# A change to a kernel

A Trainium2 kernel in Tile. Each change is traced through the code before it is run; then its result is given, and at the end why.

## The inputs

From the reference program:

~~~python
D_MODEL = 1024
BATCH = 1
SEQ = 512
DEPTH = 1
DEC_BATCH = 8
DEC_SEQ = 4
PAST_LEN = 1024
PAGE_SIZE = 128
A_HEADS = 8
A_HEAD_DIM = 64
A_WIDTH = A_HEADS * A_HEAD_DIM
B_HEADS = 4
B_KEY_DIM = 128
B_VAL_DIM = 128
B_KEY_WIDTH = B_HEADS * B_KEY_DIM
B_WIDTH = B_HEADS * B_VAL_DIM
MIX_WIDTH = A_WIDTH + B_WIDTH
PROJ_SPLITS = (A_WIDTH, A_WIDTH, A_WIDTH, B_KEY_WIDTH, B_KEY_WIDTH, B_WIDTH, B_WIDTH)
IN_WIDTH = 3 * A_WIDTH + 2 * B_KEY_WIDTH + 2 * B_WIDTH
MOBA_BLOCK = 256
MOBA_TOPK = 3
Q_CHUNK = 64
HG_CHUNK = 16
N_BUCKETS = 32
REL_MAX_DIST = 4096
D_FF = 2816
NORM_EPS = 1e-6
NEG_INF = -1e30
kernel_name = 'hymba_moba_hgrn2_macaron_step'
_drawn_inputs = setup_inputs
def setup_inputs(seed: int = 0) -> dict:
    key = jax.random.key(seed)
    ks = jax.random.split(key, 24)
    n_pages = PAST_LEN // PAGE_SIZE
    n_used = DEC_BATCH * n_pages
    n_phys = n_used + n_used // 4
    def nrm(k, shape, scale):
        return scale * jax.random.normal(k, shape, jnp.float32)
    def gain(k, shape):
        return 1.0 + 0.02 * jax.random.normal(k, shape, jnp.float32)
    page_table = jax.random.permutation(ks[5], n_phys)[:n_used].reshape(DEC_BATCH, n_pages).astype(jnp.int32)
    return {
        'x_prompt': nrm(ks[0], (BATCH, SEQ, D_MODEL), 1.0),
        'x_sample': nrm(ks[1], (DEC_BATCH, DEC_SEQ, D_MODEL), 1.0),
        'cache_k': nrm(ks[2], (DEPTH, n_phys, PAGE_SIZE, A_HEADS, A_HEAD_DIM), 1.0),
        'cache_v': nrm(ks[3], (DEPTH, n_phys, PAGE_SIZE, A_HEADS, A_HEAD_DIM), 1.0),
        'state_hgrn': nrm(ks[4], (DEPTH, DEC_BATCH, B_HEADS, B_KEY_DIM, B_VAL_DIM), 0.5),
        'page_table': page_table,
        'rel_bias_table': nrm(ks[6], (N_BUCKETS, A_HEADS), 0.5),
        'lb_logits': nrm(ks[7], (DEPTH + 1, B_KEY_WIDTH), 1.0),
        'ffn1_norm': gain(ks[8], (DEPTH, D_MODEL)),
        'ffn1_gate': nrm(ks[9], (DEPTH, D_MODEL, D_FF), D_MODEL ** -0.5),
        'ffn1_up': nrm(ks[10], (DEPTH, D_MODEL, D_FF), D_MODEL ** -0.5),
        'ffn1_down': nrm(ks[11], (DEPTH, D_FF, D_MODEL), D_FF ** -0.5),
        'mix_norm': gain(ks[12], (DEPTH, D_MODEL)),
        'w_in': nrm(ks[13], (DEPTH, D_MODEL, IN_WIDTH), D_MODEL ** -0.5),
        'q_norm': gain(ks[14], (DEPTH, A_HEAD_DIM)),
        'k_norm': gain(ks[15], (DEPTH, A_HEAD_DIM)),
        'hgrn_out_norm': gain(ks[16], (DEPTH, B_WIDTH)),
        'w_out': nrm(ks[17], (DEPTH, MIX_WIDTH, D_MODEL), MIX_WIDTH ** -0.5),
        'ffn2_norm': gain(ks[18], (DEPTH, D_MODEL)),
        'ffn2_gate': nrm(ks[19], (DEPTH, D_MODEL, D_FF), D_MODEL ** -0.5),
        'ffn2_up': nrm(ks[20], (DEPTH, D_MODEL, D_FF), D_MODEL ** -0.5),
        'ffn2_down': nrm(ks[21], (DEPTH, D_FF, D_MODEL), D_FF ** -0.5),
    }
def setup_inputs(seed=0):
    import zlib
    import numpy as np
    out = dict(_drawn_inputs(seed))
    spreads = {}
    factors = {'ffn1_norm': 6.325,
     'q_norm': 200.0,
     'k_norm': 26.833,
     'hgrn_out_norm': 159.987,
     'ffn2_norm': 26.22,
     'rel_bias_table': 57.36,
     'cache_k': 3.148,
     'cache_v': 3.152}
    for name, (base, spread) in spreads.items():
        noise = np.random.default_rng([zlib.crc32(name.encode()), seed]).standard_normal(out[name].shape)
        drawn = base * np.exp(spread * noise) if base else spread * noise
        out[name] = __import__('jax').numpy.asarray(drawn.astype(out[name].dtype))
    for name, factor in factors.items():
        out[name] = (out[name] * factor).astype(out[name].dtype)
    return out
~~~

## The kernel

This version passes the check below. Parts that the changes do not touch are left out, as marked.

~~~python
from contextlib import ExitStack, contextmanager
import numpy as np
import concourse.bacc as bacc
import concourse.bass as bass
import concourse.tile as tile
from concourse import mybir
from concourse.bass_utils import run_bass_kernel_spmd
F32 = mybir.dt.float32
F32R = mybir.dt.float32r
I32 = mybir.dt.int32
U8 = mybir.dt.uint8
AF = mybir.ActivationFunctionType
ALU = mybir.AluOpType
AX = mybir.AxisListType
PSUM = bass.MemoryType.PSUM
DRAM = bass.MemoryType.DRAM
D = 1024
KD = D // 128
SEQ = 512
DB = 8
DS = 4
NS = DB * DS
T = SEQ + NS
HT = T // 2
FF = 2816
NFF = FF // 128
FGROUPS = ((0, 8), (8, 8), (16, 6))
AW = 512
HEADS = 8
HD = 64
BH = 4
PAST = 1024
PAGE = 128
NPHYS = 80
EPS = 1e-6
NEG = -1e30
SCALE = HD ** -0.5
COLS = {"qa": 0, "ka": 512, "va": 1024, "qb": 1536, "fb": 2048, "ib": 2560, "gb": 3072}
BUCKET_STARTS = (16, 23, 32, 46, 64, 91, 128, 182, 256, 363, 512, 725, 1024)
RLEN = 1155
RTOP = 1027
RWIN = 639
MAGIC = 1597463007.0
NZ = 4
OVER = 0.0027
MANUAL = True
PRIO = {"head": 4, "prompt": 1, "rest": 2, "score": 0}
IN_ORDER = [(n, int(j)) for n, j in (x.split(":") for x in (
# ... lines 49 to 78 left out
class Engine:
    BASE = {"dve": 0.07, "act": 0.1, "pool": 0.15}
    ELEM = {"dve": 1.04e-3, "act": 0.83e-3, "pool": 2.0e-3}
    def __init__(self, order, part, real):
        self.order, self.part, self.real = order, part, real
    @staticmethod
    def tensors(args, kw):
        for x in list(args) + list(kw.values()):
            t = getattr(x, "tensor", x)
            if hasattr(t, "name") and hasattr(x, "shape"):
                yield t.name
    @staticmethod
    def free(ap):
        n = 1
        for d in ap.shape[1:]:
            n *= d
        return n
    def __getattr__(self, op):
        real = getattr(self.real, op)
        def call(*args, **kw):
            r = real(*args, **kw)
            names = list(self.tensors(args, kw))
            if op == "dma_start":
                self.order.dma(self.part, 4 * args[1].shape[0] * self.free(args[1]), names)
            elif op == "indirect_dma_start":
                self.order.dma(self.part, 4 * args[0].shape[0] * self.free(args[0]),
                               names + [args[3].ap.tensor.name], 1.0)
            else:
                self.order.spend(self.part, self.cost(op, args, kw), names, op)
            return r
# ... lines 109 to 124 left out
class Order:
    def __init__(self):
        self.free = dict.fromkeys(("pe", "dve", "act", "pool", "sp", "dma"), 0.0)
        self.written, self.touched, self.slots = {}, {}, {}
        self.t = 0.0
        self.count = 0
        self.chains = []
    def arrival(self, tile):
        self.t = max(self.t, self.written.get(tile.tensor.name, 0.0))
    def born(self, pool, tag, bufs, name):
        q = self.slots.setdefault((id(pool), tag), [])
        if len(q) == bufs:
            old = q.pop(0)
            self.written[name] = self.touched[name] = self.touched.get(old, 0.0)
        q.append(name)
    def start(self, part, names):
        s = self.free[part]
        for i, n in enumerate(names):
            t = self.touched.get(n, 0.0) if i == 0 else self.written.get(n, 0.0)
            s = max(s, t + 0.1)
        return s
    def spend(self, part, cost, names, op):
        if part == "pe":
            s = self.free[part]
            for n in names[1:]:
                s = max(s, self.written.get(n, 0.0) + 0.1)
            if names[0] not in self.open:
                s = max(s, self.touched.get(names[0], 0.0) + 0.1)
            self.open = {names[0]}
# ... lines 154 to 163 left out
    def dma(self, part, size, names, cost=0.06):
        s = self.start(part, names)
        self.free[part] = s + cost
        e = max(self.free["dma"], s + cost + 1.5) + size / 330e3
        self.free["dma"] = e
        for n in names:
            self.touched[n] = max(e, self.touched.get(n, 0.0))
        self.written[names[0]] = e + 0.3
    def spawn(self, gen, prio=0):
        self.count += 1
        c = {"gen": gen, "ready": self.t, "prio": prio, "wait": None, "n": self.count}
        self.chains.append(c)
    def step(self, c):
        self.t = c["ready"]
        try:
            c["wait"] = next(c["gen"])
        except StopIteration:
            self.chains.remove(c)
        c["ready"] = self.t
    def run(self, backbone):
        wait, done = None, False
        def able(c):
            return c["wait"] is None or c["wait"]()
        while not done or self.chains:
            now = self.free["pe"]
            ready = [c for c in self.chains if able(c)]
            due = [c for c in ready if c["ready"] <= now]
            if due:
                self.step(min(due, key=lambda c: (c["prio"], c["n"])))
            elif not done and (wait is None or wait()):
                self.t = 0.0
                try:
                    wait = next(backbone)
                except StopIteration:
                    done = True
            else:
                assert ready, "every chain waits for another"
                c = min(ready, key=lambda c: c["ready"])
                self.free["pe"] = max(now, c["ready"])
                self.step(c)
class Core:
    def __init__(self, nc, order):
        self.tensor = Engine(order, "pe", nc.tensor)
        self.vector = Engine(order, "dve", nc.vector)
        self.scalar = Engine(order, "act", nc.scalar)
        self.gpsimd = Engine(order, "pool", nc.gpsimd)
        self.sync = Engine(order, "sp", nc.sync)
        self.allow_non_contiguous_dma = nc.allow_non_contiguous_dma
class Build:
    def __init__(self, tc, a, o, ctx):
        self.tc, self.a, self.o, self.ctx = tc, a, o, ctx
        self.order = Order()
        self.nc = Core(tc.nc, self.order)
        self.n = self.nmm = self.nsm = 0
        self.px_kind = None
    def tl(self, pool, shape, tag, dt=F32, bufs=1):
        self.n += 1
        t = pool.tile(list(shape), dt, name=f"{tag}_{self.n}", tag=tag, bufs=bufs)
        self.order.born(pool, tag, bufs, t.name)
        return t
    def mm2(self):
        self.nmm += 1
        pool = self.px if self.px_kind == "mm" and self.nmm % 2 else self.ps
        return self.tl(pool, [128, 2, 512], "mm")
    def sm(self):
        self.nsm += 1
        if self.px_kind == "sm" and self.nsm % 3 == 0:
            return self.tl(self.px, [128, 512], "sm", bufs=2)
        return self.tl(self.ps, [128, 512], "sm", bufs=4)
    @contextmanager
    def psum_rest(self, kind):
        with self.tc.tile_pool(name="psum_" + kind, bufs=1, space=PSUM) as self.px:
            self.px_kind = kind
            yield
            self.px_kind = None
    @staticmethod
    def halves(x):
        return x.rearrange("p (h t) -> p h t", h=2)
    @staticmethod
    def tiles(x):
        return x.rearrange("p (i c) -> p i c", i=4)
    def weight_blocks(self):
        a, out = self.a, []
        def block(m, r0, nk, c0):
            out.append((m[r0:r0 + 128 * nk, c0:c0 + 128], nk))
        def ffn(p):
            for g0, ng in FGROUPS:
                for f in range(g0, g0 + ng):
                    block(a[p + "_gate"][0], 0, KD, 128 * f)
                    block(a[p + "_up"][0], 0, KD, 128 * f)
                for m in range(KD):
                    block(a[p + "_down"][0], 128 * g0, ng, 128 * m)
        ffn("ffn1")
        for n, j in IN_ORDER:
            block(a["w_in"][0], 0, KD, COLS[n] + 128 * j)
        for m in range(KD):
            block(a["w_out"][0], 0, KD, 128 * m)
        ffn("ffn2")
        return out
    def w_dma(self):
        if self.w_loaded < len(self.blocks):
            src, nk = self.blocks[self.w_loaded]
            raw = self.tl(self.wp, [128, 8, 128], "raw", bufs=2)
            self.nc.sync.dma_start(raw[:, :nk], src.rearrange("(k p) m -> p k m", p=128))
            self.w_raw.append((raw, nk))
            self.w_loaded += 1
    def w_split(self):
        if self.w_raw:
            nc = self.nc
            raw, nk = self.w_raw.pop(0)
            hi = self.tl(self.wp, [128, 8, 128], "whi", F32R, bufs=2)
            lo = self.tl(self.wp, [128, 8, 128], "wlo", F32R, bufs=2)
            nc.scalar.copy(hi[:, :nk], raw[:, :nk])
            nc.vector.tensor_tensor(lo[:, :nk], raw[:, :nk], hi[:, :nk].bitcast(F32), op=ALU.subtract)
            self.w_ready.append((hi, lo))
    def first_weights(self):
        nc = self.nc
        src, nk = self.blocks[self.w_loaded]
        self.w_loaded += 1
        raw = self.tl(self.wp, [128, 8, 128], "raw", bufs=2)
        hi = self.tl(self.wp, [128, 8, 128], "whi", F32R, bufs=2)
        lo = self.tl(self.wp, [128, 8, 128], "wlo", F32R, bufs=2)
        parts = [slice(i, i + nk // 2) for i in (0, nk // 2)]
        def load(i):
            nc.sync.dma_start(raw[:, parts[i]], src.rearrange("(k p) m -> p k m", p=128)[:, parts[i]])
        def split(i):
            k = parts[i]
            nc.scalar.copy(hi[:, k], raw[:, k])
            nc.vector.tensor_tensor(lo[:, k], raw[:, k], hi[:, k].bitcast(F32), op=ALU.subtract)
        return (hi, lo), load, split
    def next_w(self):
        if not self.w_ready:
            self.w_split()
            self.w_dma()
        w = self.w_ready.pop(0)
        if not self.w_ready:
            self.w_split()
        if len(self.w_raw) < 2:
            self.w_dma()
        return w
    def gemm_unit(self, ps, w, k, x, first, last):
        nc = self.nc
        (hi, lo), (xh, xl) = w, x
        for i, (ww, xx) in enumerate(((hi, xh), (hi, xl), (lo, xh))):
            for h in range(2):
                nc.tensor.matmul(ps[:, h, :HT], ww[:, k], xx[:, h * HT:(h + 1) * HT],
                                 start=first and i == 0, stop=last and i == 2)
    def gemm(self, ps, x, nk, order=None):
        w = self.next_w()
        ks = order or range(nk)
        for n, k in enumerate(ks):
            self.gemm_unit(ps, w, k, x[k], n == 0, n == nk - 1)
            yield
    def split_x(self, src, k, scale, pool=None):
        nc = self.nc
        hi = self.tl(pool or self.xp, [128, T], f"xh{k}", F32R)
        lo = self.tl(pool or self.xp, [128, T], f"xl{k}", F32R)
        if scale is None:
            nc.scalar.copy(hi, src)
            nc.vector.tensor_tensor(lo, src, hi.bitcast(F32), op=ALU.subtract)
        else:
            nc.scalar.activation(hi, src, AF.Identity, scale=scale)
            nc.vector.scalar_tensor_tensor(lo, src, scale, hi.bitcast(F32), op0=ALU.mult, op1=ALU.subtract)
        return hi, lo
    def rsqrt(self, src, scale, n, tag):
        nc = self.nc
        v = self.tl(self.sp, [128, n], "v_" + tag)
        nc.vector.tensor_scalar(v, src, scale, EPS, op0=ALU.mult, op1=ALU.add)
        yi = self.tl(self.sp, [128, n], "y_" + tag, I32, bufs=2)
        t = self.tl(self.sp, [128, n], "t_" + tag)
        nc.vector.tensor_scalar(yi, v.bitcast(I32), 1, None, op0=ALU.logical_shift_right)
        nc.vector.tensor_scalar(yi, yi, -1.0, MAGIC, op0=ALU.mult, op1=ALU.add)
        y = yi.bitcast(F32)
        for _ in range(3):
            nc.vector.tensor_tensor(t, y, y, op=ALU.mult)
# ... lines 339 to 342 left out
    def norm_add(self, m, x):
        nc = self.nc
        if m == 0:
            self.sq = self.tl(self.sp, [128, T], "sqsum")
            nc.scalar.activation(self.sq, x, AF.Square)
        else:
            s = self.tl(self.sp, [128, T], "sq1", bufs=2)
            nc.scalar.activation(s, x, AF.Square)
            (nc.vector if m == KD - 1 else nc.gpsimd).tensor_tensor(self.sq, self.sq, s, op=ALU.add)
    def norm(self):
# ... lines 353 to 355 left out
        pa, pb = self.sm(), self.sm()
        for i, t0 in enumerate(self.TOK0):
            p = pa[:, 128 * i:128 * i + 128] if i < 4 else pb[:, :128]
            nc.tensor.matmul(p, self.sq[:, t0:t0 + 128], self.ones, start=True, stop=True)
        v = self.tl(self.sp, [128, 5], "nv")
        nc.vector.tensor_copy(v[:, :4], self.tiles(pa)[:, :, 0])
# ... lines 362 to 365 left out
        for i in range(5):
            p = pa[:, 128 * i:128 * i + 128] if i < 4 else pb[:, :128]
            nc.tensor.matmul(p, r[:, i:i + 1].to_broadcast([128, 128]), self.ident, start=True, stop=True)
        R = self.tl(self.sp, [128, T], "R")
        nc.vector.tensor_copy(R[:, :SEQ], pa)
        nc.scalar.copy(R[:, SEQ:], pb[:, 96:128])
        self.R = R
    def have_R(self):
        return self.R is not None
    def hidden(self, pool, i, pg):
        nc = self.nc
# ... lines 377 to 381 left out
        def then(pu):
            h = self.tl(pool, [128, T], "t_h", bufs=2)
            nc.vector.tensor_tensor(self.halves(h), pu[:, :, :HT], self.halves(s), op=ALU.mult)
            hi = self.tl(pool, [128, T], f"hh{i}", F32R)
            lo = self.tl(pool, [128, T], f"hl{i}", F32R)
            nc.scalar.copy(hi, h)
            nc.vector.tensor_tensor(lo, h, hi.bitcast(F32), op=ALU.subtract)
            return hi, lo
        return then
    def ffn(self, pool, x, xg, done, first=None):
        nc = self.nc
        for g0, ng in FGROUPS:
            hs = []
            late = []
            for f in range(g0, g0 + ng):
                if f == 0 and first:
                    for tag, p in zip(("t_s", "t_h"), first):
                        d = self.tl(pool, [128, T], tag, bufs=2)
                        nc.scalar.copy(self.halves(d), p[:, :, :HT])
                        late.append(self.halves(d))
                    continue
                pg = self.mm2()
                yield from self.gemm(pg, xg, KD)
                if late or self.R is None:
                    pu = self.mm2()
                    yield from self.gemm(pu, xg, KD)
                    yield self.have_R
                    if late:
# ... lines 410 to 413 left out
                then = self.hidden(pool, f - g0, pg)
                pu = self.mm2()
                yield from self.gemm(pu, xg, KD)
                hs.append(then(pu))
            for m in range(KD):
                pd = self.mm2()
                yield from self.gemm(pd, hs, ng)
                nc.vector.scalar_tensor_tensor(self.halves(x[m]), pd[:, :, :HT], 0.5, self.halves(x[m]),
                                               op0=ALU.mult, op1=ALU.add)
                if g0 + ng == NFF:
                    done(m)
    def setup(self):
        nc, a, ctx, tc = self.nc, self.a, self.ctx, self.tc
        self.cp = ctx.enter_context(tc.tile_pool(name="const", bufs=1))
        self.sp = ctx.enter_context(tc.tile_pool(name="small", bufs=1))
        self.wp = ctx.enter_context(tc.tile_pool(name="weights", bufs=1))
        self.xp = ctx.enter_context(tc.tile_pool(name="xg", bufs=1))
        self.ps = ctx.enter_context(tc.tile_pool(name="psum", bufs=1, space=PSUM))
        self.dp = ctx.enter_context(tc.tile_pool(name="scratch", bufs=1, space=DRAM))
        fc = self.cp.tile([128, 142], F32, name="fc")
# ... lines 434 to 438 left out
        self.ones = self.cp.tile([128, 128], F32, name="ones")
        nc.vector.memset(self.ones, 1.0)
        self.gains = self.cp.tile([128, 3, KD], F32, name="gains")
    def small(self, rp):
        nc, a = self.nc, self.a
        loads = []
        def load(dst, src):
            loads.append((dst, src))
        self.lm = self.cp.tile([128, 7, 64], U8, name="lm")
        self.lmi = rp.tile([128, 7, 64], I32, name="lmi")
        load(self.lmi, a["lmask"].rearrange("p (l c) -> p l c", l=7))
        self.qkg = self.cp.tile([128, 2], F32, name="qkg")
        for i, n in enumerate(("k_norm", "q_norm")):
            for h in range(2):
                load(self.qkg[64 * h:64 * h + 64, i:i + 1], a[n].rearrange("l d -> d l"))
        self.gkrow = self.cp.tile([128, 2, HD], F32, name="gkrow")
# ... lines 455 to 457 left out
        self.hgain = self.cp.tile([128, BH], F32, name="hgain")
        load(self.hgain, a["hgrn_out_norm"].rearrange("l (h v) -> v (l h)", h=BH))
        self.lbl = self.cp.tile([128, 2, BH], F32, name="lbl")
        for i in range(2):
            load(self.lbl[:, i], a["lb_logits"][i].rearrange("(h k) -> k h", h=BH))
        self.pt = self.cp.tile([128, DB], I32, name="pt")
# ... lines 464 to 467 left out
        self.ic = self.cp.tile([128, 5], I32, name="ic")
        load(self.ic, a["iconst"])
        self.tab = rp.tile([33, HEADS], F32, name="tab")
        nc.gpsimd.memset(self.tab[32:33], NEG)
        load(self.tab[:32], a["rel_bias_table"])
        self.oh = rp.tile([33, RLEN], F32, name="oh")
        load(self.oh, a["onehot"])
        self.rs = rp.tile([HEADS, RLEN], F32, name="rsb")
        for dst, src in loads:
            self.order.t = self.order.free["pe"] + 4.0
            yield
            with nc.allow_non_contiguous_dma(reason="small vectors laid over partitions"):
                nc.sync.dma_start(dst, src)
        self.order.t = self.order.free["pe"] + 10.0
        yield
        self.small_setup()
    def small_setup(self):
# ... lines 485 to 487 left out
        mx = self.cp.tile([128, BH], F32, name="lbmax")
# ... lines 489 to 494 left out
        fs = self.cp.tile([128, 3, BH], F32, name="fscale")
# ... lines 496 to 499 left out
        self.idx = self.cp.tile([128, DB, 4], I32, name="idx")
# ... lines 501 to 503 left out
        for c0 in range(0, RLEN, 512):
            n = min(512, RLEN - c0)
            p = self.sm()
            nc.tensor.matmul(p[:HEADS, :n], self.tab, self.oh[:, c0:c0 + n], start=True, stop=True)
            nc.vector.tensor_copy(self.rs[:, c0:c0 + n], p[:HEADS, :n])
        rd = self.dp.tile([HEADS, RLEN], F32, name="rbias")
        nc.sync.dma_start(rd, self.rs)
        self.rp = self.dp.tile([HEADS, 128, RWIN], F32, name="rprompt")
        nc.sync.dma_start(self.rp, bass.AP(tensor=rd.tensor, offset=rd.offset + RLEN - RWIN,
                                           ap=[[RLEN, HEADS], [0, 128], [1, RWIN]]))
        self.rq = self.dp.tile([HEADS, DS, RLEN], F32, name="rsample")
        nc.sync.dma_start(self.rq, bass.AP(tensor=rd.tensor, offset=rd.offset,
                                           ap=[[RLEN, HEADS], [0, DS], [1, RLEN]]))
    def load_x(self, p, x):
        nc, a = self.nc, self.a
        gr = p.tile([3 * KD, 128], F32, name="grow")
        for i, n in enumerate(("ffn1_norm", "mix_norm", "ffn2_norm")):
            nc.scalar.dma_start(gr[KD * i:KD * i + KD], a[n].rearrange("l (k p) -> (l k) p", p=128))
        s = p.tile([NS, D], F32, name="xins")
        nc.scalar.dma_start(s, a["x_sample"].rearrange("b t d -> (b t) d"))
        xin = p.tile([128, 4, D], F32, name="xin")
        src = a["x_prompt"][0].rearrange("(i p) d -> p i d", p=128)
        def load(c, n):
            nc.sync.dma_start(xin[:, :, c:c + n], src[:, :, c:c + n])
        self.blocks = self.weight_blocks()
        self.w_loaded, self.w_raw, self.w_ready = 0, [], []
        w = [self.first_weights() for _ in range(2)]
        load(0, 128)
# ... lines 532 to 543 left out
        def turn(k):
            if k < KD:
                turned[k] = ps = self.sm()
                for i in range(4):
                    nc.tensor.transpose(ps[:, 128 * i:128 * i + 128], xin[:, i, 128 * k:128 * k + 128], self.ident)
        def take(k):
            if k % 2:
                nc.vector.tensor_copy(x[k][:, :SEQ], turned[k])
            else:
                nc.scalar.copy(x[k][:, :SEQ], turned[k])
            xg.append(self.split_x(x[k], k, self.gains[:, 0, k:k + 1]))
        turn(0)
        pss = self.sm()
        for k in range(KD):
            nc.tensor.transpose(pss[:, NS * k:NS * k + NS], s[:, 128 * k:128 * k + 128], self.ident[:NS, :NS])
        xs = p.tile([128, KD, NS], F32, name="xs")
        nc.vector.tensor_copy(xs, pss[:, :KD * NS].rearrange("p (k t) -> p k t", k=KD))
        for k in range(KD):
            nc.gpsimd.tensor_copy(x[k][:, SEQ:], xs[:, k])
        turn(1)
        w[0][2](0)
        take(0)
        ps = [self.mm2(), self.mm2()]
        LAG = 3
        for n in range(KD + LAG):
            turn(n + 2)
            if n == 1:
                w[0][2](1)
            if n + 1 < KD:
                take(n + 1)
            if n == 1:
                w[1][2](0)
            if n == 2:
                w[1][2](1)
            if n < KD:
                self.norm_add(n, x[n])
            for m in range(2):
                k = n - LAG * m
                if 0 <= k < KD:
                    self.gemm_unit(ps[m], w[m][0], k, xg[k], k == 0, k == KD - 1)
                if n == 4 and m == 0:
                    self.w_dma()
                    self.w_dma()
                if n == KD - 1 and m == 0:
                    self.w_split()
        self.w_split()
        self.w_dma()
        self.w_dma()
        return xg, ps
    def ffn1(self, xspill):
        nc = self.nc
        with self.tc.tile_pool(name="ffn1", bufs=1) as pool, self.tc.tile_pool(name="relb", bufs=1) as rp, \
                self.psum_rest("mm"):
            x = [pool.tile([128, T], F32, name=f"x{k}") for k in range(KD)]
            with self.tc.tile_pool(name="xin", bufs=1) as p:
                xg, first = self.load_x(p, x)
            self.order.spawn(self.norm())
            self.R = None
            self.order.spawn(self.small(rp))
            out = []
            def done(m):
                out.append(self.split_x(x[m], m, self.gains[:, 1, m:m + 1]))
                self.norm_add(m, x[m])
                nc.sync.dma_start(xspill[m], x[m])
            yield from self.ffn(pool, x, xg, done, first)
        self.R = None
        self.order.spawn(self.norm())
        self.xg = out
    def project(self, pool, tag, scale=None, bufs=1):
        nc = self.nc
        ps = self.mm2()
        yield from self.gemm(ps, self.xg, KD)
        yield self.have_R
        z = self.tl(pool, [128, T], tag, bufs=bufs)
        if scale is None:
            nc.vector.tensor_tensor(self.halves(z), ps[:, :, :HT], self.halves(self.R), op=ALU.mult)
        else:
            nc.vector.scalar_tensor_tensor(self.halves(z), ps[:, :, :HT], scale, self.halves(self.R),
                                           op0=ALU.mult, op1=ALU.mult)
        return z
    def to_tokens(self, z, dst, dst_s, eng=None):
        nc = self.nc
        ps, p2 = self.sm(), self.sm()
        for i in range(4):
            nc.tensor.transpose(ps[:, 128 * i:128 * i + 128], z[:, 128 * i:128 * i + 128], self.ident)
        nc.tensor.transpose(p2[:NS, :128], z[:, SEQ:], self.ident)
        nc.scalar.copy(dst, self.tiles(ps))
        nc.vector.tensor_copy(dst_s, p2[:NS, :128])
    def pair_qk(self, j, zk, zq):
        nc, mp = self.nc, self.mp
        yield
        p1, p2, p3 = self.sm(), self.sm(), self.sm()
# ... lines 636 to 665 left out
        for h in range(2):
            nc.tensor.matmul(p3[64 * h:64 * h + 64, :NS], r[96:128, 18 + h:19 + h].to_broadcast([NS, 64]),
                             self.ident[96:128, 96:128], start=True, stop=True)
        kn = self.tl(mp, [128, SEQ], "kn", bufs=2)
        nc.scalar.activation(kn, p1, AF.Identity, scale=self.qkg[:, 0:1])
# ... lines 671 to 684 left out
    def pair_v(self, j, z):
        nc, mp = self.nc, self.mp
        yield
        vt = self.tl(mp, [128, 4, 128], "vt", bufs=2)
        self.to_tokens(z, vt, self.vs[:, 128 * j:128 * j + 128])
        nc.sync.dma_start(self.o["v_prompt"][0, 0].rearrange("(i p) h d -> p i (h d)", p=128)
                          [:, :, 128 * j:128 * j + 128], vt)
        self.vts[j] = vt
        self.nv += 1
        self.z_free += 1
        if self.nv == 4:
            nc.sync.dma_start(self.o["v_sample"][0].rearrange("b t h d -> (b t) (h d)"), self.vs)
    def bias_load(self, j):
        for hh in range(2):
            B = self.tl(self.mp, [128, 512], f"bias{hh}", bufs=self.NBIAS)
            self.nc.sync.dma_start(B, bass.AP(tensor=self.rp.tensor,
                                              offset=self.rp.offset + (2 * j + hh) * 128 * RWIN + 127,
                                              ap=[[RWIN - 1, 128], [1, 512]]))
            self.bias[2 * j + hh] = B
    def prompt_tile(self, j, i):
        nc, mp = self.nc, self.mp
        kn, qn, rq = self.pair[j]
        vt = self.vts[j]
        n = 128 * (i + 1)
        yield lambda: self.ntile[j] >= i - 1
        s, P = [], []
        for hh in range(2):
            hs = slice(64 * hh, 64 * hh + 64)
            ps = self.sm()
            nc.tensor.matmul(ps[:, :n], qn[hs, 128 * i:128 * i + 128], kn[hs, :n], start=True, stop=True)
            x = self.tl(mp, [128, 512], f"sc{hh}", bufs=2)
            nc.vector.scalar_tensor_tensor(x[:, :n], ps[:, :n], rq[:, 2 * i + hh:2 * i + hh + 1],
                                           self.bias[2 * j + hh][:, 384 - 128 * i:512], op0=ALU.mult, op1=ALU.add)
            st = self.tl(mp, [128, 3], f"st{hh}", bufs=2)
            nc.vector.tensor_reduce(st[:, 0:1], x[:, :n], axis=AX.X, op=ALU.max, negate=True)
            nc.scalar.activation(x[:, :n], x[:, :n], AF.Exp, bias=st[:, 0:1], accum_out=st[:, 1:2])
            nc.vector.reciprocal(st[:, 2:3], st[:, 1:2])
# ... lines 722 to 743 left out
    def prompt_pair(self, j):
        yield lambda: self.nqk > j and self.nv > j and self.done_prompt >= j
        for i in range(4):
            self.order.spawn(self.prompt_tile(j, i), PRIO["prompt"])
        yield lambda: self.ntile[j] == 4
        if j + self.NBIAS < 4:
            self.bias_load(j + self.NBIAS)
        self.done_prompt += 1
    def sample_setup(self):
        nc, mp = self.nc, self.mp
        self.KS = mp.tile([128, 4, NS], F32, name="KS")
        self.QB = mp.tile([128, DB * 32 + 24], F32, name="QB")
        nc.gpsimd.memset(self.QB, 0.0)
        self.vs = mp.tile([NS, 512], F32, name="vs")
        self.AS = mp.tile([128, 4, NS], F32, name="AS")
        sb = mp.tile([128, PAST + DS], F32, name="sbias")
# ... lines 760 to 770 left out
    def gather(self, src, b, q, tag, bufs):
        t = self.tl(self.mp, [128, 1024], tag, bufs=bufs)
        rows = src[0].rearrange("n (r s) h d -> (n r) (s h d)", s=2)
        self.nc.gpsimd.indirect_dma_start(t, None, rows,
                                          bass.IndirectOffsetOnAxis(ap=self.idx[:, b, q:q + 1], axis=0))
        return t.rearrange("p (s c) -> p s c", s=2)
    def load_k(self, b, q):
        self.kq[b, q] = self.gather(self.a["cache_k"], b, q, "K", self.NK)
    def load_v(self, b, q):
        self.vq[b, q] = self.gather(self.a["cache_v"], b, q, "V", self.NV)
    @staticmethod
    def ahead(b, q, n):
        x = 4 * b + q + n
        return (x // 4, x % 4) if x < 4 * DB else None
    def sample_scores(self, b):
        nc, mp = self.nc, self.mp
        SC = self.tl(mp, [128, PAST + NS], "SC", bufs=2)
        G = self.tl(mp, [128, 5, 4], "G", bufs=2)
        for q in range(4):
            K = self.kq.pop((b, q))
            self.order.arrival(K)
            yield
            KT = self.tl(mp, [128, 4, 2, 128], "KT", bufs=self.NKT)
            for jp in range(2):
# ... lines 795 to 801 left out
                nc.scalar.copy(dst, ps)
            nx = self.ahead(b, q, self.NK)
            if nx:
                self.load_k(*nx)
            yield
            S = self.sm()[:, :256]
            for j in range(4):
                nc.tensor.matmul(S[32 * j:32 * j + 32], self.QB[:, 32 * b + 8 * j:32 * b + 8 * j + 32],
                                 KT[:, j].rearrange("p a b -> p (a b)"), start=True, stop=True)
            nc.vector.scalar_tensor_tensor(SC[:, 256 * q:256 * q + 256], S, SCALE,
                                           self.sbias[:, 256 * q:256 * q + 256], op0=ALU.mult, op1=ALU.add)
            nc.vector.tensor_reduce(G[:, q], S.rearrange("p (i n q) -> p n i q", i=2, n=4), axis=AX.XY, op=ALU.add)
        own = self.sm()
        for j in range(4):
            nc.tensor.matmul(own[32 * j:32 * j + 32, :DS], self.QB[:, 32 * b + 8 * j:32 * b + 8 * j + 32],
                             self.KS[:, j, DS * b:DS * b + DS], start=True, stop=True)
        nc.gpsimd.memset(SC[:, PAST:], NEG)
        oc = slice(PAST + DS * b, PAST + DS * b + DS)
        nc.vector.scalar_tensor_tensor(SC[:, oc], own[:, :DS], SCALE, self.sbias[:, PAST:], op0=ALU.mult, op1=ALU.add)
        self.scored[b] = (SC, G)
    def sample_rest(self, b):
        nc, mp = self.nc, self.mp
        SC, G = self.scored.pop(b)
# ... lines 825 to 836 left out
        nc.vector.tensor_reduce(bm[:, 4:5], SC[:, oc], axis=AX.X, op=ALU.max)
        nc.vector.tensor_reduce(nm, bm, axis=AX.X, op=ALU.max, negate=True)
        nc.vector.tensor_scalar(eb, pen, nm, None, op0=ALU.add)
        for n in range(4):
# ... lines 841 to 843 left out
        PT = self.tl(mp, [128, 8 * 32 + 24], "PT")
        nc.gpsimd.memset(PT[:, 256:], 0.0)
        PO = self.tl(mp, [NS, 32 + 24], "PO")
# ... lines 847 to 854 left out
        ps = self.sm()
# ... lines 856 to 864 left out
        for q in range(4):
# ... lines 866 to 868 left out
            V = self.vq.pop((b, q))
            for i in range(2):
                ii = 2 * q + i
                for j in range(4):
                    nc.tensor.matmul(o[32 * j:32 * j + 32, :128], PT[:, 32 * ii + 8 * j:32 * ii + 8 * j + 32],
                                     V[:, i, 128 * j:128 * j + 128], start=ii == 0, stop=False)
            nx = self.ahead(b, q, self.NV)
            if nx:
                self.load_v(*nx)
        for j in range(4):
            nc.tensor.matmul(o[32 * j:32 * j + 32, :128], PO[:, 8 * j:8 * j + 32],
                             self.vs[:, 128 * j:128 * j + 128], start=False, stop=True)
        ob = self.tl(mp, [128, 128], "ob")
        nc.vector.tensor_scalar(ob, o[:, :128], rs, None, op0=ALU.mult)
# ... lines 883 to 890 left out
    def first_gathers(self):
        yield lambda: self.nqk >= 3
        for i in range(self.NK):
            self.load_k(i // 4, i % 4)
        yield lambda: self.nqk == 4
        for i in range(self.NV):
            self.load_v(i // 4, i % 4)
    def samples_scores(self):
        yield lambda: self.nqk == 4
        for b in range(DB):
            if b >= 2:
                yield lambda b=b: self.soft_done >= b - 1
            yield from self.sample_scores(b)
            yield
    def samples_rest(self):
        for b in range(DB):
            yield lambda b=b: b in self.scored and self.nv == 4
            yield from self.sample_rest(b)
            yield
    def hgrn_head(self, h, zf, zq, zi):
        nc, mp, a = self.nc, self.mp, self.a
# ... lines 912 to 922 left out
        V = self.tl(mp, [128, 4, 128], "hV")
# ... lines 924 to 929 left out
        def lr(x, n, w):
            v = x[:, :n].rearrange("p (m two w) -> p m two w", two=2, w=w)
            return v[:, :, 0], v[:, :, 1]
        def prepare(lv):
            w = 1 << lv
            n = T if lv < 2 else SEQ
            if lv == 0:
                KH = k
            else:
                KH = self.tl(mp, [128, T], "hkh", bufs=2)
# ... lines 940 to 943 left out
            QH = self.tl(mp, [128, T // 2], "hqh", bufs=2)
# ... lines 945 to 952 left out
        at = self.tl(mp, [128, 4, 128], "at")
# ... lines 954 to 961 left out
        ps, p2 = self.sm(), self.sm()
        for i in range(4):
            nc.tensor.matmul(ps[:, 128 * i:128 * i + 128], k[:, 128 * i:128 * i + 128], q[:, 128 * i:128 * i + 128],
                             start=True, stop=True)
        nc.tensor.matmul(p2[:NS, :NS], k[:, SEQ:], q[:, SEQ:], start=True, stop=True)
        nc.vector.tensor_tensor(at, self.tiles(ps), self.ident[:, None, :].to_broadcast([128, 4, 128]), op=ALU.mult)
        nc.vector.tensor_tensor(ats[:, :NS], p2[:NS, :NS], self.ident[:NS, :NS], op=ALU.mult)
        b128 = self.tl(mp, [128, 2, 128], "b128")
        b256 = self.tl(mp, [128, 2, 2, 128], "hkt")
        for lv in range(9):
            w = 1 << lv
            KH, QH = hold
# ... lines 974 to 980 left out
            if lv < 7:
                for i in range(4):
                    nc.tensor.matmul(ps[:, 128 * i:128 * i + 128], KH[:, 128 * i:128 * i + 128],
                                     QH[:, 128 * (i // 2):128 * (i // 2) + 128], start=True, stop=True)
                if lv < 2:
                    p2 = self.sm()
                    nc.tensor.matmul(p2[:NS, :16], KH[:, SEQ:], QH[:, 256:272], start=True, stop=True)
                dst = at.rearrange("p i (m two w) -> p i m two w", two=2, w=w)[:, :, :, 1]
                msk = self.lm[:, lv, None, :].to_broadcast([128, 4, 64]).rearrange("p i (m w) -> p i m w", w=w)
# ... lines 990 to 997 left out
            elif lv == 7:
                for i in range(2):
                    nc.tensor.matmul(ps[:, 128 * i:128 * i + 128], KH[:, 256 * i:256 * i + 128],
                                     QH[:, 128 * i:128 * i + 128], start=True, stop=True)
                nc.scalar.copy(b128, ps[:, :256].rearrange("p (i c) -> p i c", i=2))
            else:
                for i in range(2):
                    nc.tensor.matmul(ps[:, 256 * i:256 * i + 256], KH[:, 128 * i:128 * i + 128], QH[:, :256],
                                     start=True, stop=True)
                nc.scalar.copy(b256, ps.rearrange("p (i j c) -> p i j c", i=2, j=2))
            yield
# ... lines 1009 to 1018 left out
        for i in range(4):
# ... lines 1020 to 1022 left out
            if i >= 2:
                terms += [(b256[:, s, i - 2], V[:, s]) for s in range(2)]
            for n, (aa, vv) in enumerate(terms):
                nc.tensor.matmul(po[:, 128 * i:128 * i + 128], aa, vv, start=n == 0, stop=n == len(terms) - 1)
        ot = self.tl(mp, [128, 4, 128], "ot")
        ms = self.tl(mp, [128, 6], "ms")
# ... lines 1029 to 1043 left out
        ps = self.sm()
# ... lines 1045 to 1049 left out
        for g in range(2):
# ... lines 1051 to 1064 left out
                x = p2[:, :256].rearrange("p (b x) -> p b x", b=DB)[:, :, :DS]
                if h in self.rec_set:
                    nc.vector.scalar_tensor_tensor(rec[:, :SEQ], p1, gn, rec[:, :SEQ], op0=ALU.mult, op1=ALU.mult)
                    nc.vector.scalar_tensor_tensor(rs, x, gn, rs, op0=ALU.mult, op1=ALU.mult)
                else:
                    nc.scalar.activation(rec[:, :SEQ], p1, AF.Identity, scale=gn)
                    nc.vector.tensor_scalar(rs, x, gn, None, op0=ALU.mult)
                self.rec_set.add(h)
                self.recd.add(h)
            ps = self.sm()
            nc.tensor.matmul(ps, kts, vm.rearrange("p b v -> p (b v)"), start=True, stop=True)
            nc.vector.tensor_tensor(s, s, ps.rearrange("p (b v) -> p b v", b=4), op=ALU.add)
            nc.sync.dma_start(self.o["state_sample"][0, 4 * g:4 * g + 4, h].rearrange("b k v -> k b v"), s)
        self.heads_done = h + 1
    def gate(self, j, z):
        nc = self.nc
        first = j not in self.rec_set
        t = self.rec[j] if first else self.tl(self.sp, [128, T], "sq1", bufs=2)
        nc.scalar.activation(t, z, AF.Tanh)
        nc.vector.scalar_tensor_tensor(t, t, 1.0, z, op0=ALU.add, op1=ALU.mult)
        if not first:
            nc.vector.tensor_tensor(self.rec[j], self.rec[j], t, op=ALU.mult)
        self.rec_set.add(j)
        self.gated.add(j)
    def heads(self):
        for h in range(BH):
            yield lambda h=h: h in self.zs
            yield from self.hgrn_head(h, *self.zs.pop(h))
            yield
    def split_mixed(self, parts):
        nc = self.nc
        for ready, k in parts:
            yield ready
            if k < 4:
                nc.vector.tensor_copy(self.attn[k][:, SEQ:], self.AS[:, k])
            self.mixed[k] = self.split_x(self.attn[k] if k < 4 else self.rec[k - 4], k, None)
    NBIAS, NK, NV, NKT = 1, 3, 3, 1
    def mix(self):
        nc = self.nc
        with self.tc.tile_pool(name="mix", bufs=1) as mp, self.psum_rest("sm"):
            self.mp = mp
            self.attn = [mp.tile([128, T], F32, name=f"attn{j}") for j in range(4)]
            self.rec = [mp.tile([128, T], F32, name=f"rec{j}") for j in range(4)]
            self.pair, self.vts, self.bias, self.kq, self.vq = {}, {}, {}, {}, {}
            self.scored, self.zs = {}, {}
            self.ntile = [0] * 4
            self.nqk = self.nv = self.done_prompt = self.soft_done = self.rest_done = 0
            self.heads_done = 0
            self.rec_set, self.gated, self.recd = set(), set(), set()
            self.z_used, self.z_free = 0, 0
            self.sample_setup()
            for j in range(self.NBIAS):
                self.bias_load(j)
            spawn = self.order.spawn
            for j in range(4):
                spawn(self.prompt_pair(j), 1)
            spawn(self.first_gathers(), 0)
            spawn(self.heads(), PRIO["head"])
            spawn(self.samples_rest(), PRIO["rest"])
            spawn(self.samples_scores(), PRIO["score"])
            zp = {}
            for n, j in IN_ORDER:
                if n == "gb":
                    yield lambda: self.z_used - self.z_free < NZ
                    z = yield from self.project(mp, "z", 0.5, bufs=NZ)
                    self.z_used += 1
                    self.z_free += 1
                    self.gate(j, z)
                    continue
                if n in ("ka", "va"):
                    yield lambda j=j: j < 2 or self.done_prompt >= j - 1
                if n != "gb":
                    yield lambda: self.z_used - self.z_free < NZ
                z = yield from self.project(mp, "z", 0.5 if n in ("fb", "qb") else None, bufs=NZ)
                self.z_used += 1
                zp[n, j] = z
                if n == "qa":
                    c = self.order.spawn(self.pair_qk(j, zp["ka", j], z), 0)
                elif n == "va":
                    self.order.spawn(self.pair_v(j, z), 0)
                elif n == "ib":
                    self.zs[j] = (zp["fb", j], zp["qb", j], z)
            self.mixed = {}
            parts = [(lambda h=h: h in self.gated and h in self.recd, 4 + h) for h in range(3)]
            parts += [(lambda: self.rest_done == DB and self.done_prompt == 4, j) for j in range(4)]
            parts += [(lambda: 3 in self.gated and 3 in self.recd, 7)]
            self.order.spawn(self.split_mixed(parts), 1)
            self.wo = self.mm2()
            w = self.next_w()
            for i, (_, k) in enumerate(parts):
                yield lambda i=i: len(self.mixed) > i
                self.gemm_unit(self.wo, w, k, self.mixed[k], i == 0, i == KD - 1)
                yield
            yield lambda: self.heads_done == BH
            self.mix_order = [k for _, k in parts]
    def ffn2(self, xspill):
        nc = self.nc
        with self.tc.tile_pool(name="ffn2", bufs=1) as pool, self.psum_rest("mm"):
            x = [pool.tile([128, T], F32, name=f"y{k}") for k in range(KD)]
            for k in range(KD):
                nc.gpsimd.dma_start(x[k], xspill[k])
            xg = []
            for m in range(KD):
                if m == 0:
                    ps = self.wo
                else:
                    ps = self.mm2()
                    yield from self.gemm(ps, self.mixed, KD, self.mix_order)
                nc.vector.tensor_tensor(self.halves(x[m]), ps[:, :, :HT], self.halves(x[m]), op=ALU.add)
                xg.append(self.split_x(x[m], m, self.gains[:, 2, m:m + 1], pool))
                self.norm_add(m, x[m])
            self.R = None
            self.order.spawn(self.norm())
            out = self.o["y_prompt"][0].rearrange("(i p) d -> p i d", p=128)
            out_s = self.o["y_sample"].rearrange("b t d -> (b t) d")
            def store(m):
                yield
                y = self.tl(pool, [128, 4, 128], "yt", bufs=2)
                ys = self.tl(pool, [NS, 128], "ys", bufs=2)
                self.to_tokens(x[m], y, ys)
                nc.sync.dma_start(out[:, :, 128 * m:128 * m + 128], y)
                nc.sync.dma_start(out_s[:, 128 * m:128 * m + 128], ys)
                self.stored += 1
            self.stored = 0
            yield from self.ffn(pool, x, xg, lambda m: self.order.spawn(store(m)))
            yield lambda: self.stored == KD
    def run(self):
        self.setup()
        xspill = [self.dp.tile([128, T], F32, name=f"xs{k}") for k in range(KD)]
        def backbone():
            yield from self.ffn1(xspill)
            yield from self.mix()
            yield from self.ffn2(xspill)
        if MANUAL:
            with self.tc.manual_schedule():
                self.order.run(backbone())
        else:
            self.order.run(backbone())
OUTPUTS = {
    "y_prompt": (1, SEQ, D), "y_sample": (DB, DS, D),
    "k_prompt": (1, 1, SEQ, HEADS, HD), "v_prompt": (1, 1, SEQ, HEADS, HD),
    "state_prompt": (1, 1, BH, 128, 128),
    "k_sample": (1, DB, DS, HEADS, HD), "v_sample": (1, DB, DS, HEADS, HD),
    "state_sample": (1, DB, BH, 128, 128),
}
def kernel(**inputs):
# ... lines 1211 to 1214 left out
    a = {n: nc.dram_tensor(n, list(v.shape), mybir.dt.from_np(v.dtype), kind="ExternalInput").ap()
         for n, v in arrays.items()}
    o = {n: nc.dram_tensor(n, list(s), F32, kind="ExternalOutput").ap() for n, s in OUTPUTS.items()}
    with tile.TileContext(nc) as tc, ExitStack() as ctx:
        Build(tc, a, o, ctx).run()
    nc.finalize()
# ... lines 1221 to 1223 left out
~~~

## The check

Each version is built for the chip and then run in the instruction-level simulator with its race detector on. The run must end, and the outputs must be finite and agree with the reference within bounds. A version can fail by a data race, a semaphore race, a deadlock, NaN or inf, wrong values, a read of memory that it has not written, or a refusal by the build. The simulator fills memory that was never written with NaN and refuses most reads of bytes that still belong to an earlier tile. Tile gives a tile its slot at its first write; tiles of one tag take their slots in the order in which the code first writes them, while other ready work may be reordered; a deadlock over slots is found when the kernel is built. The race detector takes semaphore waits and drains, with what follows from them, as order. Queue order serves between TensorE's matmuls and transposes, except in the row-tile case below; on another engine it does not order a compute instruction's write after an earlier compute instruction's read, whatever the distance. It also counts as data races, when nothing orders them, two engines on one PSUM bank and 32-partition quadrant, reads included; two matmuls from different row tiles of one tiling mode into one bank and quadrant; and two Pool instructions in which different Q7 cores both read or both write the same 16 partitions, the cores being counted from each operand's start partition. A wait on an engine's compute instruction covers its earlier compute instructions. Most reads of SBUF or PSUM bytes last written under another tensor's name are refused, padding included.

## Change 1, to the kernel above

~~~diff
--- before.py
+++ after.py
@@ -1,4 +1,4 @@
-from contextlib import ExitStack, contextmanager
+from contextlib import ExitStack
 import numpy as np
 import concourse.bacc as bacc
 import concourse.bass as bass
@@ -214,28 +214,16 @@
         self.tc, self.a, self.o, self.ctx = tc, a, o, ctx
         self.order = Order()
         self.nc = Core(tc.nc, self.order)
-        self.n = self.nmm = self.nsm = 0
-        self.px_kind = None
+        self.n = 0
     def tl(self, pool, shape, tag, dt=F32, bufs=1):
         self.n += 1
         t = pool.tile(list(shape), dt, name=f"{tag}_{self.n}", tag=tag, bufs=bufs)
         self.order.born(pool, tag, bufs, t.name)
         return t
     def mm2(self):
-        self.nmm += 1
-        pool = self.px if self.px_kind == "mm" and self.nmm % 2 else self.ps
-        return self.tl(pool, [128, 2, 512], "mm")
+        return self.tl(self.ps, [128, 2, 512], "mm", bufs=2)
     def sm(self):
-        self.nsm += 1
-        if self.px_kind == "sm" and self.nsm % 3 == 0:
-            return self.tl(self.px, [128, 512], "sm", bufs=2)
         return self.tl(self.ps, [128, 512], "sm", bufs=4)
-    @contextmanager
-    def psum_rest(self, kind):
-        with self.tc.tile_pool(name="psum_" + kind, bufs=1, space=PSUM) as self.px:
-            self.px_kind = kind
-            yield
-            self.px_kind = None
     @staticmethod
     def halves(x):
         return x.rearrange("p (h t) -> p h t", h=2)
@@ -291,12 +279,12 @@
             nc.scalar.copy(hi[:, k], raw[:, k])
             nc.vector.tensor_tensor(lo[:, k], raw[:, k], hi[:, k].bitcast(F32), op=ALU.subtract)
         return (hi, lo), load, split
-    def next_w(self):
+    def next_w(self, ahead=True):
         if not self.w_ready:
             self.w_split()
             self.w_dma()
         w = self.w_ready.pop(0)
-        if not self.w_ready:
+        if ahead and not self.w_ready:
             self.w_split()
         if len(self.w_raw) < 2:
             self.w_dma()
@@ -592,8 +580,7 @@
         return xg, ps
     def ffn1(self, xspill):
         nc = self.nc
-        with self.tc.tile_pool(name="ffn1", bufs=1) as pool, self.tc.tile_pool(name="relb", bufs=1) as rp, \
-                self.psum_rest("mm"):
+        with self.tc.tile_pool(name="ffn1", bufs=1) as pool, self.tc.tile_pool(name="relb", bufs=1) as rp:
             x = [pool.tile([128, T], F32, name=f"x{k}") for k in range(KD)]
             with self.tc.tile_pool(name="xin", bufs=1) as p:
                 xg, first = self.load_x(p, x)
@@ -1101,7 +1088,7 @@
     NBIAS, NK, NV, NKT = 1, 3, 3, 1
     def mix(self):
         nc = self.nc
-        with self.tc.tile_pool(name="mix", bufs=1) as mp, self.psum_rest("sm"):
+        with self.tc.tile_pool(name="mix", bufs=1) as mp:
             self.mp = mp
             self.attn = [mp.tile([128, T], F32, name=f"attn{j}") for j in range(4)]
             self.rec = [mp.tile([128, T], F32, name=f"rec{j}") for j in range(4)]
@@ -1149,24 +1136,30 @@
             parts += [(lambda: self.rest_done == DB and self.done_prompt == 4, j) for j in range(4)]
             parts += [(lambda: 3 in self.gated and 3 in self.recd, 7)]
             self.order.spawn(self.split_mixed(parts), 1)
-            self.wo = self.mm2()
-            w = self.next_w()
-            for i, (_, k) in enumerate(parts):
-                yield lambda i=i: len(self.mixed) > i
-                self.gemm_unit(self.wo, w, k, self.mixed[k], i == 0, i == KD - 1)
-                yield
+            self.wo = [(m, self.mm2(), self.next_w(m == 0)) for m in range(2)]
+            LAG = 3
+            for n in range(KD + LAG):
+                for m, ps, w in self.wo:
+                    i = n - LAG * m
+                    if 0 <= i < KD:
+                        k = parts[i][1]
+                        yield lambda i=i: len(self.mixed) > i
+                        self.gemm_unit(ps, w, k, self.mixed[k], i == 0, i == KD - 1)
+                        yield
+                if n == KD - 1:
+                    self.w_split()
             yield lambda: self.heads_done == BH
             self.mix_order = [k for _, k in parts]
     def ffn2(self, xspill):
         nc = self.nc
-        with self.tc.tile_pool(name="ffn2", bufs=1) as pool, self.psum_rest("mm"):
+        with self.tc.tile_pool(name="ffn2", bufs=1) as pool:
             x = [pool.tile([128, T], F32, name=f"y{k}") for k in range(KD)]
             for k in range(KD):
                 nc.gpsimd.dma_start(x[k], xspill[k])
             xg = []
             for m in range(KD):
-                if m == 0:
-                    ps = self.wo
+                if m < 2:
+                    ps = self.wo[m][1]
                 else:
                     ps = self.mm2()
                     yield from self.gemm(ps, self.mixed, KD, self.mix_order)
~~~

### Trace

**Step 1, the hunks in order.**
- Import: `contextmanager` goes.
- `__init__`: `nmm`, `nsm` and `px_kind` go.
- `mm2`: tag "mm" becomes `bufs=2` in `self.ps`, always.
- `sm`: tag "sm" keeps `bufs=4` in `self.ps` and no longer takes every third tile from `px`. `psum_rest` is removed.
- `next_w`: an `ahead` flag can suppress the forward split (tags raw, whi, wlo).
- `ffn1`, `mix`, `ffn2`: the second PSUM pool is no longer opened.
- End of `mix`: `self.wo` becomes a list of two (m, PSUM, weights), with two staggered accumulations and a `w_split` at n = 7.
- `ffn2`: m = 0 and 1 take their PSUM from `self.wo[m][1]`.

**Step 2, names.** Does a removed name survive in use? `@contextmanager` decorated only `psum_rest`. All three `self.psum_rest(...)` uses leave their `with` statements. `self.px` was read only in `mm2`, `sm` and `psum_rest`. Some lines are left out (among them in `setup`, `norm`, `sample_rest`), but the diff claims no change there, and nothing printed reads `px_kind`. No printed line is left dangling.

**Step 3, PSUM space.** An "mm" tile is [128, 2, 512] fp32: 2*512*4 = 4096 bytes, two banks. Two slots give 8192 bytes. An "sm" tile is 2048 bytes, and four slots give 8192. The sum is 16384 bytes per partition, exactly the 8 banks of 2 KiB that the Trainium skill's PSUM page gives. Before, `ps` held 4096 + 8192 and `px` 4096, the same total. It fits with nothing spare.

**Step 4, mm slots in ffn1.** Before, odd `nmm` went to `px` and even to `ps`, one slot each. Now there are two slots of one tag. `load_x` takes two; in `ffn`, at f = 0, `nc.scalar.copy(self.halves(d), p[:, :, :HT])` reads both before the next gemm writes. Then `pg` and `pu` are live together: two. `hidden(pool, f - g0, pg)` and `then(pu)` follow before the next `mm2`. In the down loop `pd` is read by `scalar_tensor_tensor` at once, so at most two are live.
Could a gemm hit a bank that VectorE still reads? Tile makes the new slot's first write wait for the old tile's accessors. The slots are whole banks, so two live tiles never share one.

**Step 5, mm slots in mix.** `project` takes one, runs the gemm, yields for R, then reads it. The backbone is a single generator, so only one is live. At the end `self.wo` takes both slots. Does another chain call `mm2` while both are held? The old code held its only "mm" slot (`px_kind` was "sm") in `self.wo` while `split_mixed` and the heads ran on. A chain's `mm2` there would have had no slot until `ffn2` read `wo`, so the passing order contains no such call. The printed chains call only `sm`. In `ffn2`, m = 0 reads slot 0 and m = 1 slot 1 before m = 2 calls `mm2`.

**Step 6, sm slots in mix.** This is the real reduction: 4 + 2 slots become 4. Does a step need five live at once?
- `pair_qk` takes three.
- `to_tokens` takes two and reads both before any yield.
- `sample_scores` takes `S`, consumed by two VectorE operations with no yield; `own` likewise.
- `prompt_tile` takes one `ps` per hh, read at once.
- `hgrn_head` takes `ps, p2` together, read by the two mask products without a yield; in the level loop each `ps` is evacuated before `yield`.
- `small_setup` takes one at a time; `norm` takes two.
- `sample_rest` uses an `o` over the four q turns, with the yields possibly among the omitted lines.

What is held across a yield in `pair_qk`, `norm`, `prompt_tile` and `sample_rest` is partly in omitted lines. Printed waits limit the overlap: `samples_rest` starts only at `self.nv == 4`, so a held `o` comes late, after most pair work. In the late phase `o` (1) plus a transient two makes three. This count cannot be completed from the printed lines, and no printed line reaches five.

Did the old code enjoy six freely? No: every third tile went to a two-slot tag, so two long-held tiles there would have blocked the next such tile. That makes widespread holding unlikely but does not prove a limit of four.

**Step 7, weights.** Steady state before the end of `mix`: `w_ready = [w0]`, `w_raw` has two entries. `next_w(True)` pops w0, finds `w_ready` empty and splits w1 into the slot of the last gb weight, whose gemm is fully written. `w_raw` drops to 1 and `w_dma` refills it to 2. `next_w(False)` pops w1, makes no split, and `w_raw` is 2, so no load. Both whi/wlo slots now hold w0 and w1.
Is a third split written too early? `if n == KD - 1: self.w_split()` follows the m loop. At n = 7, m = 0 has i = 7, its last unit, and m = 1 has i = 4. So w2 takes w0's slot after every w0 reader is written, while w1 stays for n = 8, 9, 10. Had `ahead` stayed true for m = 1, w2 would have needed w0's slot before w0's matmuls; the flag prevents that cycle.

**Step 8, weights in ffn2.** m = 2: `w_ready = [w2]` is popped, the split makes w3 in w1's slot (its last matmul was at n = 10), `w_raw` goes 1 to 0, and `w_dma` brings it to 1. Each later call pops, splits one and loads one, so block order is kept. At the end `w_loaded` equals the block count, `w_dma` does nothing, and the last `w_split` finds an empty list. The final pop still has its weight: the prior call split it. The lookahead is one load shorter, a matter of time only. The raw tag has at most two unsplit tiles.

**Step 9, the staggered loop.** n runs 0 to 10. n = 0: m = 0, i = 0, start. n = 3: m = 0, i = 3, then m = 1, i = 0, start. n = 10: m = 1, i = 7, stop. Each accumulates k over `parts` order 4, 5, 6, 0, 1, 2, 3, 7, eight terms. The two groups are open together in different banks, and within one `ps` the halves h sit in separate banks, so a start clears no other group's bits; the PSUM page confines the clear to one bank. `yield lambda i=i: len(self.mixed) > i` guards each k, and `i`, `k` are used right after it.

**Step 10, values and lifetimes.** Blocks for `w_out` are in m order, so w1 is m = 1 and `ffn2` adds `self.wo[1][1]` to x[1]. `mixed` lives in `xp`, the weights in `wp`, the PSUM in `ps`; all outlive the mix pool. The wait for `heads_done == BH` stays.

**Step 11, weighing.** The forecast is that it passes. The riskiest new access is the split of w2 over w0's slot, closed by the placement of `if n == KD - 1` after unit i = 7 of m = 0. The remaining doubt is a slot deadlock on "sm" with four slots, which rests on omitted yields.

Verdict before the run: it passes the check (chance of passing: 79 in 100).

### Result

The version passed the check.

## Why change 1 passed

A near version deadlocked:

~~~text
DeadlockException: Deadlock detected!
Tile V_1388_9222 (needed by I-9225, InstDMACopy from kernel.py::99) is waiting for a slot of tag 'V' of pool 'mix' (bufs=3); all of that tag's slots are held by V_1316_8879, V_1317_8891, V_1342_9031.
Tile whi_1356_9089 (needed by I-9091, InstTensorCopy from kernel.py::99) is waiting for a slot of tag 'whi' of pool 'weights' (bufs=2); all of that tag's slots are held by whi_1307_8823, whi_1352_9082.
Tile raw_1358_9093 (needed by I-9094, InstDMACopy from kernel.py::99) is waiting for a slot of tag 'raw' of pool 'weights' (bufs=2); all of that tag's slots are held by raw_1309_8827, raw_1354_9086.
[cut]
~~~

From that version to this one:

~~~diff
--- before.py
+++ after.py
@@ -280,10 +280,10 @@
             nc.vector.tensor_tensor(lo[:, k], raw[:, k], hi[:, k].bitcast(F32), op=ALU.subtract)
         return (hi, lo), load, split
-    def next_w(self):
+    def next_w(self, ahead=True):
         if not self.w_ready:
             self.w_split()
             self.w_dma()
         w = self.w_ready.pop(0)
-        if not self.w_ready:
+        if ahead and not self.w_ready:
             self.w_split()
         if len(self.w_raw) < 2:
@@ -1137,5 +1137,5 @@
             parts += [(lambda: 3 in self.gated and 3 in self.recd, 7)]
             self.order.spawn(self.split_mixed(parts), 1)
-            self.wo = [(m, self.mm2(), self.next_w()) for m in range(2)]
+            self.wo = [(m, self.mm2(), self.next_w(m == 0)) for m in range(2)]
             LAG = 3
             for n in range(KD + LAG):
@@ -1149,5 +1149,4 @@
                 if n == KD - 1:
                     self.w_split()
-                    self.w_dma()
             yield lambda: self.heads_done == BH
             self.mix_order = [k for _, k in parts]
~~~

The risky place is the third split weight while two `w_out` accumulations are open. Tags whi and wlo have two slots each, and `self.wo` keeps w0 and w1 from before the first `gemm_unit`. `next_w(m == 0)` is true for m = 0, which splits w1, and false for m = 1, so w2 is not split there. The only further split stands under `if n == KD - 1`. There m = 0 has just written i = 7, its last unit, so w0's slot can be freed; w1 is needed until n = 10.

The near version called `next_w()` for both. Its second call split w2 before any matmul of w0 had been written. The message shows this: whi_1356_9089 waits while whi_1307_8823 and whi_1352_9082, by the code w0 and w1, hold both slots. The load after it, raw_1358_9093, waits because raw_1309_8827, by the code the source of w2, is not yet split. The V line is likely a consequence of the stalled queues. The rule comes from the stated slot behaviour and the message: a tile gets a slot at first write, and under `manual_schedule`, where each engine issues its instructions in the written order, the holders of all of a tag's slots, whose readers come later in the written order, cannot release them if those readers depend on work queued behind that waiting write on its engine. For PSUM, two "mm" tiles and four "sm" tiles fill 16384 bytes.

On a chip. No chip run of this version is shown, and a pass in the simulator leaves that open.

The trace in hindsight. The forecast was right. Step 7 decided it: it named the cycle that `ahead` prevents and checked that n = 7 comes after w0's last unit while w1 still has n = 8, 9, 10. The recounts hold: `w_raw` is 2 after both calls, 1 after the split at n = 7, and 1 after each later call while blocks remain. Step 6 rested partly on left-out lines of `pair_qk`, `norm`, `hgrn_head` and `sample_rest` and left the count of live "sm" tiles open; the pass settles that four slots suffice in this written order. It also settles that no left-out line still needs a removed name, as step 2 assumed. The split of w3 at n = 7, which the near version would have tried over w1's slot, was not run.

To carry over. When two accumulations that hold prefetched weights are interleaved, count the weight tiles first written before the oldest one's last reader, including those that a helper splits ahead, against the tag's `bufs`.
